# A change to a kernel

A Trainium2 kernel in raw Bass. Each change is traced through the code before it is run; then its result is given, and at the end why.

## The inputs

From the reference program:

~~~python
D_MODEL = 1024
BATCH = 1
SEQ = 256
DEPTH = 1
HEAD_DIM = 64
BRANCH_WIDTH = D_MODEL // 2
N_BRANCH = 3
CONV_WIDTH = BRANCH_WIDTH
CONV_K = 3
FOX_HEADS = BRANCH_WIDTH // HEAD_DIM
SWA_HEADS = BRANCH_WIDTH // HEAD_DIM
SWA_KV_HEADS = 2
SWA_GROUP = SWA_HEADS // SWA_KV_HEADS
WINDOW = 128
BLOCK = 128
N_BUCKETS = 32
MAX_DISTANCE = WINDOW
MEM_LEN = 256
X_HEADS = 4
X_HEAD_DIM = D_MODEL // X_HEADS
_FF_RAW = -(-8 * D_MODEL // 3)
D_FF = -(-_FF_RAW // 256) * 256
IN_COLS = (3 * CONV_WIDTH + 3 * FOX_HEADS * HEAD_DIM + FOX_HEADS
           + (SWA_HEADS + 2 * SWA_KV_HEADS) * HEAD_DIM + N_BRANCH * D_MODEL)
RMS_EPS = 1e-6
NEG_INF = -1e30
HG_HEADS = 8
HG_KEY_DIM = 128
HG_VAL_DIM = D_MODEL // HG_HEADS
HG_KEY = HG_HEADS * HG_KEY_DIM
HG_VAL = HG_HEADS * HG_VAL_DIM
HG_CHUNK = 64
SG_GROUPS = 8
SG_GROUP_DIM = 64
SG_WIDTH = SG_GROUPS * SG_GROUP_DIM
SG_CHUNK = 128
FFN_HIDDEN = ((8 * D_MODEL // 3 + 255) // 256) * 256
PLE_DIM = 256
EPS = 1e-6
def setup_inputs(seed=0):
    out = dict(first_inputs(seed))
    for name, value in second_inputs(seed + 1).items():
        if name != "x":
            out[name + "_2"] = value
    return out
def setup_inputs(seed=0):
    import zlib
    import numpy as np
    out = dict(_drawn_inputs(seed))
    spreads = {}
    factors = {'sink': 7.578,
     'xattn_norm_g': 4.187,
     'mem_norm_g': 2.726,
     'hg_norm_2': 2.713,
     'sg_ln_g_2': 2.677,
     'sg_ln_b_2': 5.68}
    for name, (base, spread) in spreads.items():
        noise = np.random.default_rng([zlib.crc32(name.encode()), seed]).standard_normal(out[name].shape)
        drawn = base * np.exp(spread * noise) if base else spread * noise
        out[name] = jnp.asarray(drawn.astype(out[name].dtype))
    for name, factor in factors.items():
        out[name] = (out[name] * factor).astype(out[name].dtype)
    return out
~~~

## The kernel

This version passes the check below. Parts that the changes do not touch are left out, as marked.

~~~python
import numpy as np
import concourse.bass as bass
from concourse import mybir
F32 = mybir.dt.float32
F32R = mybir.dt.float32r
U8 = mybir.dt.uint8
ALU = mybir.AluOpType
ACT = mybir.ActivationFunctionType
X_AXIS = mybir.AxisListType.X
P = 128
T = 256
EPS = 1e-6
NEG = -1e30
KB = 1024
BASE = 16896
UNIT = 2048
RAW = 3
SPLIT = 3
PIECES = 11
# ... lines 20 to 25 stand in the diff
G_AT = {}
for _name, _n in G_ROWS:
    G_AT[_name] = sum(n for x, n in G_ROWS[:[g[0] for g in G_ROWS].index(_name)])
G_N = sum(n for _, n in G_ROWS)
def constants():
# ... lines 31 to 57 left out
        self.sem, self.n, self.at = nc.alloc_semaphore(name), 0, {}
        self.counted = False
    def up(self, what):
        self.n += 1
        assert self.at.get(what, self.n) == self.n, what
        self.at[what] = self.n
        return self.sem, 1
    def on(self, what):
        return self.sem, self.at[what] if self.counted else 1
# ... lines 67 to 69 left out
    def then_inc(self, *_):
        return self
# ... lines 72 to 76 left out
def build(nc, d, out):
    def at(name, shape, dt, kb):
        return nc.alloc_sbuf_tensor_at(name, shape, dt, offset=BASE + int(kb * KB))
    def pair(name, nk, kb):
        two = at(name, [P, 2, nk, T], F32R, kb)
        return two[:, 0], two[:, 1], two
    def sem(name):
        return nc.alloc_semaphore(name)
    raw = [at(f"raw{i}", [P, UNIT], F32, 8 * i) for i in range(RAW)]
    whi = [at(f"whi{i}", [P, UNIT], F32R, 24 + 8 * i) for i in range(SPLIT)]
    wlo = [at(f"wlo{i}", [P, UNIT], F32R, 48 + 8 * i) for i in range(SPLIT)]
    HA = pair("ha", 8, 72)
    GC = at("gc", [P, P], F32, 88)
    ident = at("ident", [P, P], F32, 88.5)
    ones = at("ones", [P, P], F32, 89)
# ... lines 92 to 94 left out
    Rm = at("rm", [P, T], F32, 93)
# ... lines 96 to 99 left out
    X = at("xres", [P, 8, T], F32, 96)
# ... lines 101 to 131 left out
    nsq = at("nsq", [P, 8, T], F32, 164)
    nh = at("nh", [P, 8, T], F32, 174)
# ... lines 134 to 137 left out
    PR = pair("pr", 22, 104)
    silu = [at(f"silu{i}", [P, 2, T], F32, 148 + 2 * i) for i in range(4)]
    prod = [at(f"prod{i}", [P, 2, T], F32, 156 + 2 * i) for i in range(4)]
# ... lines 141 to 164 left out
    gb = at("gb", [P, 8, T], F32, 180)
    AO = (at("ao_hi", [P, 8, T], F32R, 188), at("ao_lo", [P, 8, T], F32R, 196))
    npre = at("npre", [P, 8, T], F32, 182)
    R2 = at("r2", [P, T], F32, 206)
    h2 = at("h2", [P, 8, T], F32, 164)
# ... lines 170 to 182 stand in the diff
    fb = sc[0:16, 16:17]
    sel = sc[0:16, 40:64]
    lbc = sc[:, 100:116]
    lbm = sc[:, 116:132]
    omb = sc[:, 132:148]
# ... lines 188 to 191 left out
    banks = [nc.alloc_psum_tensor(f"ps{i}", [P, 1024], F32) for i in range(4)]
# ... lines 193 to 196 left out
    def split_sums(s):
        two = banks[s][:, :].rearrange("p (m u t) -> p m u t", u=2, t=T)
        return two[:, :, 0, :], two[:, :, 1, :]
    def wide(ap):
        return ap.rearrange("p (m t) -> p m t", t=T)
    def rows4(R, nm=4):
        return R[:, :].unsqueeze(1).broadcast_to([P, nm, T])
    def g_col(name, k):
        return GC[:, G_AT[name] + k:G_AT[name] + k + 1]
# ... lines 206 to 210 left out
    s_raw = [sem(f"ld_raw{i}") for i in range(RAW)]
    signals = []
    def signal(name):
        signals.append(Signal(nc, name))
        return signals[-1]
    unit_done, half_done = signal("pe_unit"), signal("pe_half")
    pe_turn, pe_sum, pe_score, pe_val = (signal(f"pe_{n}") for n in ("turn", "sum", "score", "value"))
    hi_done, a_split, a_evac, a_stat, a_soft, a_mix = (signal(f"act_{n}") for n in (
        "hi", "split", "evac", "stat", "soft", "mix"))
# ... lines 220 to 229 stand in the diff
    def rows_in(nk):
        return lambda r: r.rearrange("p (k n) -> p k n", k=nk)
    def cols(w, c0, n, nk_total, step=None):
        step = step or UNIT // n
        view = w.rearrange("(k p) n -> p k n", p=P)
        got = []
        for k0 in range(0, nk_total, step):
            nk = min(step, nk_total - k0)
            got.append((unit_of([(rows_in(nk), view[:, k0:k0 + nk, c0:c0 + n])], nk, n), k0, nk))
        return got
    def cols2(w, c0a, c0b, nk_total):
        view = w.rearrange("(k p) n -> p k n", p=P)
        got = ([], [])
        for k0 in range(0, nk_total, 4):
            for c, g in ((c0a, got[0]), (c0b, got[1])):
                g.append((unit_of([(rows_in(4), view[:, k0:k0 + 4, c:c + 512])], 4, 512), k0, 4))
        return list(got)
    def flat(name):
        return d[name].rearrange("a k n -> (a k) n")
# ... lines 249 to 256 left out
    for k0 in (0, 4):
        parts = []
        for kk in range(4):
# ... lines 260 to 275 left out
    U["mk0"], U["mk1"] = (cols(w_kv, 512 * i, 512, 8) for i in range(2))
    U["xq0"], U["xq1"] = (cols(flat("w_xq"), 512 * i, 512, 8) for i in range(2))
    U["mv0"], U["mv1"] = (cols(w_kv, 1024 + 512 * i, 512, 8) for i in range(2))
    U["xo0"], U["xo1"] = cols2(flat("w_xo"), 0, 512, 8)
    def ffn_units(b, gate, up, down):
        for i in range(PIECES):
# ... lines 282 to 287 stand in the diff
        U[f"ff{i}"], U[f"fb{i}"] = cols(w2, 1024 + 512 * i, 512, 8), cols(w2, 2048 + 512 * i, 512, 8)
    gate_units(0)
    U["hq0"] = cols(w2, 0, 512, 8)
    U["zv"], U["zu"] = cols(w2, 5632, 512, 8), cols(w2, 5120, 512, 8)
    for i in range(2):
        U[f"zi{i}"] = cols(w2, 3072 + 512 * i, 512, 8)
# ... lines 294 to 296 left out
    U["zg1"] = cols(w2, 4608, 512, 8)
    for i in range(2):
        U[f"gb{i}"] = cols(w2, 7168 + 512 * i, 512, 8)
    for i in range(2):
        U[f"wb{i}"] = cols(flat("w_b_2"), 512 * i, 512, 4)
# ... lines 302 to 311 stand in the diff
            return 0
        units_b = U["hq0"][0][0] + 2 <= n < U["pg0"][0][0]
# ... lines 314 to 320 stand in the diff
        return half_done.on((name, 0)) if j == 0 else whole(name)
    LEVEL = [0] + LEVELS + [128]
    def halves(ap, h):
        w = ap.rearrange("p m (b u h) -> p (m b) u h", u=2, h=h)
        return w[:, :, 0, :], w[:, :, 1, :]
    heads = [("fox", h) for h in range(8)] + [("swa", h) for h in (0, 4, 1, 5, 2, 6, 3, 7)]
    def sync(e):
        def fetch(n):
            if n >= len(units):
                return
            if n >= RAW:
                e.wait_ge(*lo_dve.on(n - RAW))
                if pool_part(n - RAW):
                    e.wait_ge(*lo_pool.on(n - RAW))
            parts, nk, ncol = units[n]
            for where, src in parts:
                e.dma_start(where(raw[n % RAW][:, 0:nk * ncol]), src).then_inc(s_raw[n % RAW], 16)
        def fetch_for(*names):
            for name in names:
                for u, _, _ in U[name]:
                    fetch(u + 2 + RAW)
# ... lines 342 to 349 left out
        for name, n in G_ROWS[2:]:
            src = d[name]
            src = src.rearrange("a b n -> (a b) n") if len(src.shape) == 3 else src
            src = src.rearrange("a (k p) -> (a k) p", p=P) if len(src.shape) == 2 else src.rearrange(
                "(k p) -> k p", p=P)
            e.dma_start(g_tm[G_AT[name]:G_AT[name] + n, :], src).then_inc(s_g, 16)
# ... lines 356 to 362 left out
        for i, (u, _, _) in enumerate(U["fq"]):
# ... lines 364 to 376 left out
        e.wait_ge(*v_split.on(("y", 15)))
# ... lines 378 to 385 left out
        def gating_loads():
            e.wait_ge(*v_split.on(("ox", 3)))
# ... lines 388 to 393 left out
        def ffn(b):
            for i in range(PIECES):
                fetch_for(f"{b}g{i}", f"{b}u{i}")
                if b == "a" and i == 0:
# ... lines 398 to 403 stand in the diff
        for k in range(2):
# ... lines 405 to 415 stand in the diff
                k0 = 4 * i + 2 * j
                e.wait_ge(*a_evac.on(("y", i, j)))
                e.dma_start(ov[:, :, k0 * P:k0 * P + T], y_tm[:, :, k0 * P:k0 * P + T]).then_inc(s_out, 16)
        e.wait_ge(s_out, 64)
    def fetch_for_pair(e, fetch, name, k):
        for i in range(2):
            fetch(U[f"{name}{i}"][k][0] + 2 + RAW)
    def tensor(e):
        def weights(n):
            parts, nk, ncol = units[n]
            _, h, l = slots(n)
            view = "p (k n) -> p k n"
            return h.rearrange(view, k=nk), l.rearrange(view, k=nk)
        def arrived(n):
            e.wait_ge(*lo_dve.on(n))
            if pool_part(n):
                e.wait_ge(*lo_pool.on(n))
        def unit(name, i, H, s, ready=None, free=None, K=8, nm=4, width=P, off=0):
            n, k0, nk = U[name][i]
            wh, wl = weights(n)
            hi_x, lo_x = H[0], H[1]
            ps = banks[s]
            if free is not None:
                e.wait_ge(*free)
            arrived(n)
            tiles = [(m, kk) for kk in range(nk) for m in range(nm)]
            if k0 + nk == K:
                tiles.sort()
            last_wait = None
            for at_, (m, kk) in enumerate(tiles):
                k = k0 + kk
                if ready is not None and ready(k) != last_wait and m == 0:
                    last_wait = ready(k)
                    e.wait_ge(*last_wait)
                for j, (a, b) in enumerate(((wh, hi_x), (wh, lo_x), (wl, hi_x))):
                    mm = e.matmul(ps[0:width, m * T:(m + 1) * T], a[:, kk, m * width:(m + 1) * width], b[:, off + k, :],
                                  start=k == 0 and j == 0 and m % 2 == 0, stop=k == K - 1 and j == 2,
                                  skip_group_check=True)
                if at_ == len(tiles) - 1:
# ... lines 455 to 478 stand in the diff
                unit(name, i, H, s, ready, free if i == 0 else None, K, **kw)
                if between is not None:
                    between(i)
        def both(names, H, ss, ready=None, frees=(None, None), between=None, K=8, **kw):
            for i in range(len(U[names[0]])):
                for g in range(2):
                    unit(names[g], i, H, ss[g], ready, frees[g] if i == 0 else None, K, **kw)
                    if between is not None:
                        between(2 * i + g)
        def unit_tm(name, i, H, s, free=None, ncol=512):
            n, k0, nk = U[name][i]
            wh, wl = weights(n)
            if free is not None:
                e.wait_ge(*free)
# ... lines 493 to 499 left out
            mm.then_inc(*unit_done.up(("unit", n)))
        def turn(name, src, s, g, free):
            if free is not None:
                e.wait_ge(*free)
            for k in range(4):
# ... lines 505 to 507 left out
                if k % 2:
                    mm.then_inc(*pe_turn.up((name, g, k // 2)))
        def rows_of(name, s, free):
            e.wait_ge(*free)
            for t_ in range(2):
                e.wait_ge(*v_stat.on(("diag", name, t_)))
                mm = e.matmul(banks[s][:, t_ * P:(t_ + 1) * P], ones[:, :], n_tm[:, 0, t_ * P:(t_ + 1) * P],
                              start=t_ == 0, stop=True, skip_group_check=True)
            mm.then_inc(*pe_sum.up(f"rows {name}"))
        def column_sums(name, buf, s, free, n, ready):
            e.wait_ge(*free)
            for k in range(n):
                if k % 2 == 0:
# ... lines 521 to 526 stand in the diff
        e.wait_ge(*v_stat.on("constants"))
        keep_busy(8)
        e.wait_ge(s_g0, 32)
        e.wait_ge(s_id, 16)
        e.transpose(banks[3][:, 512:528], g_tm[0:16, :], ident[0:16, 0:16]).then_inc(*pe_turn.up("gains a"))
# ... lines 532 to 536 left out
        n, _, _ = U["fq"][0]
        wh, wl = weights(n)
        e.wait_ge(*a_split.on(("x", 0)))
        e.wait_ge(*hi_done.on(n))
        for j, (a, b) in enumerate(((wh, HA[0]), (wh, HA[1]), (wl, HA[0]))):
            if j == 1:
                e.wait_ge(*v_split.on(("x", 0)))
# ... lines 544 to 549 left out
        mm.then_inc(*unit_done.up(("unit", n)))
# ... lines 551 to 555 left out
        e.matmul(banks[3][0:8, 0:384], relb, small[:, 0:384], start=True, stop=True).then_inc(*pe_sum.up("rel"))
# ... lines 557 to 561 left out
        e.transpose(banks[3][:, 512:512 + G_N], g_tm[0:G_N, :], ident[0:G_N, 0:G_N]).then_inc(*pe_turn.up("gains b"))
# ... lines 563 to 631 left out
        n, _, _ = U["skv"][0]
        wh, wl = weights(n)
# ... lines 634 to 672 left out
        def h_ready(name):
            return lambda k: v_split.on((name, k // 2))
# ... lines 675 to 694 left out
        def x_values(h):
# ... lines 696 to 698 left out
            if h == 2:
                e.wait_ge(*v_split.on(("ox", 0)))
# ... lines 701 to 713 left out
        e.wait_ge(*a_stat.on(("ln", "xattn")))
# ... lines 715 to 730 left out
        unit("xo0", 0, OX, 1, ox_ready, a_evac.on(("mv0", 1)))
        x_values(3)
        unit("xo1", 0, OX, 0, ox_ready, a_evac.on(("mv1", 1)))
        unit("xo0", 1, OX, 1, ox_ready)
        unit("xo1", 1, OX, 0, ox_ready)
# ... lines 736 to 743 stand in the diff
                    for g in range(8):
                        mm = e.transpose(banks[2][:, g * P:(g + 1) * P], ws[:, g, :], ident[:, :])
                    mm.then_inc(*pe_turn.up("ws"))
                if i == 0:
                    column_sums(name, nsq, sums_bank, sums_free, 2, lambda k: v_stat.on(("fold", name)))
# ... lines 749 to 755 left out
        for i in range(4):
            free = (v_evac.on("ag9"), v_evac.on("au9"), v_stat.on(("ad", 0)), v_stat.on(("ad", 1)))[i]
            piece(f"ad{i}", PR, i % 2, (lambda k: v_split.on(("prod a", k // 2))) if i == 0 else None, free, K=22)
        def mix_scores(i, n):
            h, b = LEVEL[n], n % 2
            Q_ = q if h == 0 else Qt[b]
            if h == 0:
                e.wait_ge(*v_mix.on(("q", i)))
                e.wait_ge(*v_mix.on(("k0", i)))
            else:
                e.wait_ge(*(a_mix.on(("k1", i)) if h == 1 else a_mix.on(("kup", i, n))))
                e.wait_ge(*v_mix.on(("qt", i, n)))
            for w in range(2):
                wq_ = 1 - w if h == 128 else w
                if n >= 1:
                    e.wait_ge(*mix_taken(i, n - 1, w))
                elif i == 1:
                    e.wait_ge(*mix_taken(0, 8, w))
# ... lines 774 to 776 left out
                mm.then_inc(*pe_score.up(("mix", i, n, w)))
# ... lines 778 to 830 left out
        e.wait_ge(*a_mix.on(("ln", 0, 1)))
# ... lines 832 to 837 left out
        mm.then_inc(*pe_sum.up("spatial"))
# ... lines 839 to 845 left out
        linear("ga1", HA, 1, None, v_evac.on("wb1"), lambda i: mixer(1, 9 + i))
        def ao_ready(k):
            return v_split.on(("ao", k // 4, k % 4 // 2))
        unit("wa0", 0, AO, 0, ao_ready, a_stat.on(("tanh", "ga0")))
        mixer(1, 11)
# ... lines 851 to 858 stand in the diff
            for t_ in range(2):
# ... lines 860 to 881 stand in the diff
            for j in range(2):
                k0 = 4 * i + 2 * j
                e.wait_ge(*v_stat.on(("out", i, j)))
                for t_ in range(2):
# ... lines 886 to 888 left out
                mm.then_inc(*pe_turn.up(("out", i, j)))
    def x_out(h):
        return Sb[h // 2] if h % 2 else Ob
    def mix_taken(i, n, w):
        h = LEVEL[n]
        return a_mix.on(("am", i, n, w)) if h in (0, 64, 128) else v_mix.on(("am", i, n, w))
    def scalar(e):
        def hi(n):
            if n >= len(units):
# ... lines 898 to 905 stand in the diff
                for u, _, _ in U[name]:
                    hi(u + 2)
        def tables(name):
            e.preload_act_table_set(name)
        def scaled_hi(name, H_, g, src2, gain):
            for k in range(2):
                mm = e.activation(H_[0][:, 2 * g + k, :], src2(k), ACT.Copy, scale=gain(2 * g + k))
            mm.then_inc(*a_split.up((name, g)))
        def norm_hi(name, H_, gname, s, g, js=(0, 1)):
            for j in js:
                e.wait_ge(*pe_turn.on((name, g, j)))
                scaled_hi(name, H_, 2 * g + j, lambda k: banks[s][:, (2 * j + k) * T:(2 * j + k + 1) * T],
                          lambda c: g_col(gname, c))
        def rs_tm(name, src, col):
            for t_ in range(2):
                e.activation(n_tm[:, t_, :], src[:, t_, :], ACT.Square,
                             accum_out=sc[:, col + t_:col + t_ + 1]).then_inc(*a_stat.up(("square", name, t_)))
            e.wait_ge(*a_stat.on(("square", name, 1)))
            e.activation(sc[:, col:col + 2], sc[:, col:col + 2], ACT.Ln, bias=epsc,
                         scale=1.0 / 1024).then_inc(*a_stat.up(("ln", name)))
            e.wait_ge(*a_stat.on(("ln", name)))
            e.activation(sc[:, col:col + 2], sc[:, col:col + 2], ACT.Exp, bias=zero,
                         scale=-0.5).then_inc(*a_stat.up(("rs", name)))
        def evac_tm(name, s, dst, col=None):
            e.wait_ge(*whole(name))
            for t_ in range(2):
                e.activation(dst(t_), banks[s][:, t_ * 512:t_ * 512 + 512], ACT.Copy,
                             scale=1.0 if col is None else sc[:, col + t_:col + t_ + 1]).then_inc(*a_evac.up((name, t_)))
        def squares(name, src, buf, ready, scale_of=None):
            for g in range(4):
                e.wait_ge(*ready(g))
                if scale_of is None:
                    mm = e.activation(buf[:, 2 * g:2 * g + 2, :], src[:, 2 * g:2 * g + 2, :], ACT.Square)
                else:
                    for k in (2 * g, 2 * g + 1):
                        mm = e.activation(buf[:, k, :], src[:, k, :], ACT.Square, scale=scale_of(k))
                mm.then_inc(*a_stat.up(("sq", name, g)))
        def inverse_root(name, R, src, ready, scale=1.0 / 1024, bias=epsc):
# ... lines 944 to 947 left out
        for name, n in G_ROWS[:2]:
            src = d[name].rearrange("a (k p) -> (a k) p", p=P)
# ... lines 950 to 1246 left out
        for k, (u, _, _) in enumerate(U["zu"]):
# ... lines 1248 to 1293 left out
        e.activation(BO[0][:, :, :], bo[:, :, :], ACT.Copy).then_inc(*a_split.up("bo"))
        tanh_zg(1)
        def tanh_gate(name, gi, s):
            e.wait_ge(*whole(name))
            e.activation(gi, wide(banks[s][:, :]), ACT.Tanh, bias=zero, scale=0.5).then_inc(*a_stat.up(("tanh", name)))
        for i in range(2):
            for k, (u, _, _) in enumerate(U[f"gb{i}"]):
                slot(u, 1, 1 + 2 * i + k)
            e.wait_ge(*(v_split.on("bo") if i == 0 else v_mix.on(("zg", 1))))
# ... lines 1303 to 1305 left out
        for k, (u, _, _) in enumerate(U["ga0"]):
# ... lines 1307 to 1317 left out
        hi(U["wa0"][1][0] + 2)
        hi(U["wa1"][1][0] + 2)
        for i in range(2):
            for j in range(2):
                k0 = 4 * i + 2 * j
# ... lines 1323 to 1360 stand in the diff
            for j in range(2):
                e.wait_ge(*half(f"pg{i}", j))
                e.activation(tg[i][:, 2 * j:2 * j + 2, :], banks[s][:, 512 * j:512 * j + 512], ACT.Tanh, bias=zero,
                             scale=0.5).then_inc(*a_stat.up(("tg", i, j)))
        def turn_out(i, s):
            for j in range(2):
                k0 = 4 * i + 2 * j
                e.wait_ge(*pe_turn.on(("out", i, j)))
                e.activation(y_tm[:, :, k0 * P:k0 * P + T],
                             banks[s][:, 512 * j:512 * j + 512].rearrange("p (t n) -> p t n", t=2),
                             ACT.Copy).then_inc(*a_evac.up(("y", i, j)))
# ... lines 1372 to 1375 left out
    def hi_for_pair(hi, name):
        for k in range(2):
            for i in range(2):
                hi(U[f"{name}{i}"][k][0] + 2)
    def vector(e):
        def lo(n):
            if n >= len(units):
                return
            r, h, l = slots(n)
            w = slice(pool_part(n), units[n][1] * units[n][2])
            e.wait_ge(*hi_done.on(n))
            e.tensor_tensor(l[:, w], r[:, w], h[:, w].bitcast(F32), ALU.subtract).then_inc(*lo_dve.up(n))
        def lo_for(*names):
            for name in names:
                for u, _, _ in U[name]:
                    lo(u + 2)
        def scaled_lo(name, H_, g, src2, gain):
            e.wait_ge(*a_split.on((name, g)))
            for k in range(2):
                mm = e.scalar_tensor_tensor(out=H_[1][:, 2 * g + k, :], in0=src2(k), scalar=gain(2 * g + k),
                                            in1=H_[0][:, 2 * g + k, :].bitcast(F32), op0=ALU.mult, op1=ALU.subtract)
            mm.then_inc(*v_split.up((name, g)))
        def norm_lo(name, H_, gname, s, g, js=(0, 1)):
# ... lines 1399 to 1401 left out
        def split_lo(what, hi, lo_, src, scale=1.0):
            e.wait_ge(*a_split.on(what))
            if scale == 1.0:
                e.tensor_tensor(lo_, src, hi.bitcast(F32), ALU.subtract).then_inc(*v_split.up(what))
            else:
                e.scalar_tensor_tensor(out=lo_, in0=src, scalar=scale, in1=hi.bitcast(F32), op0=ALU.mult,
                                       op1=ALU.subtract).then_inc(*v_split.up(what))
# ... lines 1409 to 1416 left out
        def evac(name, s, dst, R, scale=None, mark=True):
# ... lines 1418 to 1428 left out
            e.tensor_tensor(buf[:, 0:2, :], buf[:, 0:2, :], buf[:, 2:4, :], ALU.add).then_inc(*v_stat.up(("fold", name)))
# ... lines 1430 to 1603 left out
        def add_half(name, linear, s, i, gain, bias_ready=None):
# ... lines 1605 to 1697 left out
        e.tensor_tensor(gg, GC[:, G_AT["final_norm_g"]:G_AT["final_norm_g"] + 8],
                        GC[:, G_AT["norm_mix_pre_2"]:G_AT["norm_mix_pre_2"] + 8], ALU.mult).then_inc(*v_stat.up("gg"))
        e.wait_ge(*v_stat.on("gg"))
        def fold_in(g):
            for name, buf in (("final", nsq), ("pre", npre)):
                e.wait_ge(*a_stat.on(("sq", name, g)))
                if g >= 2:
                    e.wait_ge(*v_stat.on(("fold", name, g - 1)))
                e.tensor_tensor(buf[:, 0:2, :], buf[:, 0:2, :], buf[:, 2 * g:2 * g + 2, :], ALU.add).then_inc(
                    *v_stat.up(("folded", name) if g == 3 else ("fold", name, g)))
# ... lines 1708 to 1765 left out
                e.tensor_tensor(Kt[0][:, :, :], kf[:, :, :], kb[:, :, :], ALU.add).then_inc(*v_mix.up(("k0", i)))
# ... lines 1767 to 1861 left out
        e.wait_ge(*pe_sum.on("spatial"))
# ... lines 1863 to 1868 left out
        e.wait_ge(*a_evac.on("zu"))
# ... lines 1870 to 1882 left out
        for i in range(2):
            name, gi = f"wb{i}", gb[:, 4 * i:4 * i + 4, :]
            slot(U[name][0][0], 1, 5 + i)
            e.wait_ge(*whole(name))
# ... lines 1887 to 1889 left out
        for k, (u, _, _) in enumerate(U["ga0"]):
            slot(u, 1, 7 + k)
        lo(U["ga1"][0][0] + 2)
        mix_scores(1, 8)
        lo(U["ga1"][1][0] + 2)
# ... lines 1895 to 1904 stand in the diff
            e.wait_ge(*a_stat.on(("tanh", f"ga{i}")))
            e.wait_ge(*v_evac.on(f"wb{i}"))
            for j in range(2):
                r_, k0 = slice(2 * j, 2 * j + 2), 4 * i + 2 * j
                e.wait_ge(*half(f"wa{i}", j))
                e.scalar_tensor_tensor(out=mtmp[i][:, r_, :], in0=ga[:, k0:k0 + 2, :], scalar=1.0,
                                       in1=wide(banks[i][:, 512 * j:512 * j + 512]), op0=ALU.add,
                                       op1=ALU.mult).then_inc(*v_evac.up(("wa", i, j)))
                e.wait_ge(*v_evac.on(("wa", i, j)))
# ... lines 1914 to 1945 stand in the diff
                k0 = 4 * i + 2 * j
                g_ = tg[i][:, 2 * j:2 * j + 2, :]
                e.wait_ge(*a_stat.on(("tg", i, j)))
                e.wait_ge(*a_evac.on(("pp", i)))
                e.scalar_tensor_tensor(out=g_, in0=g_, scalar=1.0, in1=pp[:, k0:k0 + 2, :], op0=ALU.add,
                                       op1=ALU.mult).then_inc(*v_stat.up(("gated", i, j)))
                e.wait_ge(*v_stat.on(("gated", i, j)))
                e.tensor_tensor(X[:, k0:k0 + 2, :], X[:, k0:k0 + 2, :], g_, ALU.add).then_inc(*v_stat.up(("out", i, j)))
    def lo_for_pair(lo, name):
        for k in range(2):
            for i in range(2):
                lo(U[f"{name}{i}"][k][0] + 2)
    def gpsimd(e):
        def lo(n):
            c = pool_part(n) if n < len(units) else 0
            if c:
                r, h, l = slots(n)
                e.wait_ge(*hi_done.on(n))
                e.tensor_tensor(l[:, 0:c], r[:, 0:c], h[:, 0:c].bitcast(F32), ALU.subtract).then_inc(*lo_pool.up(n))
# ... lines 1965 to 1969 left out
        def mixer(i, n):
# ... lines 1971 to 1974 left out
            if n == 1:
                e.wait_ge(*a_mix.on(("log k", i, 1)))
                e.wait_ge(*v_mix.on(("in ready", i)))
# ... lines 1978 to 1985 left out
        for i, steps in enumerate(((("zv", 1), ("zu", 0), ("zu", 1), ("zi0", 0), ("zi0", 1), ("zi1", 0), ("zi1", 1)),
                                   (("gb0", 0), ("gb0", 1), ("gb1", 0), ("gb1", 1), ("wb0", 0), ("wb1", 0), ("ga0", 0)))):
            for n, (name, k) in enumerate(steps):
                before = U[name][k][0] + 1
# ... lines 1990 to 1999 left out
    with nc.Block() as block:
        @block.sync
        def _(e):
            sync(e)
        @block.tensor
        def _(e):
# ... lines 2006 to 2036 left out
~~~

## The check

Each version is built for the chip and then run in the instruction-level simulator with its race detector on. The run must end, and the outputs must be finite and agree with the reference within bounds. A version can fail by a data race, a semaphore race, a deadlock, NaN or inf, wrong values, a read of memory that it has not written, or a refusal by the build. The simulator fills memory that was never written with NaN and refuses most reads of bytes that still belong to an earlier tile. The race detector takes semaphore waits and drains, with what follows from them, as order. Queue order serves between TensorE's matmuls and transposes, except in the row-tile case below; on another engine it does not order a compute instruction's write after an earlier compute instruction's read, whatever the distance. It also counts as data races, when nothing orders them, two engines on one PSUM bank and 32-partition quadrant, reads included; two matmuls from different row tiles of one tiling mode into one bank and quadrant; and two Pool instructions in which different Q7 cores both read or both write the same 16 partitions, the cores being counted from each operand's start partition. A wait on an engine's compute instruction covers its earlier compute instructions. Most reads of SBUF or PSUM bytes last written under another tensor's name are refused, padding included.

## Change 1, to the kernel above

~~~diff
--- before.py
+++ after.py
@@ -20,6 +20,7 @@
 POOL_A = 0.3
 POOL_B = 0.33
 LEVELS = [1, 2, 4, 8, 16, 32, 64]
+ROW_BLOCKS = [(0, 1), (1, 1), (2, 2), (4, 2), (6, 2)]
 G_ROWS = [("mem_norm_g", 8), ("mix_norm_g", 8), ("xattn_norm_g", 8), ("ffn_norm_g", 8), ("final_norm_g", 8),
           ("norm_mix_pre_2", 8), ("norm_mix_post_2", 8), ("norm_ffn_pre_2", 8), ("norm_ffn_post_2", 8),
           ("hg_norm_2", 8), ("conv_w", 12), ("lb_gamma_fwd_2", 8), ("lb_gamma_bwd_2", 8)]
@@ -170,13 +171,14 @@
     ho = at("ho", [P, 4, T], F32, 140)
     hs = at("hs", [P, 4, T], F32, 144)
     hr = at("hr", [P, 4, T], F32, 148)
-    ML = (at("ml_hi", [P, 8, T], F32R, 104), at("ml_lo", [P, 8, T], F32R, 112))
+    ML = pair("ml", 8, 104)
     mtmp = [at(f"mtmp{i}", [P, 4, T], F32, 128 + 4 * i) for i in range(2)]
     mix = at("mix", [P, 8, T], F32, 182)
     p_tm = at("p_tm", [P, 2, 256], F32, 120)
     PL = (at("pl_hi", [P, 2, T], F32R, 192), at("pl_lo", [P, 2, T], F32R, 194))
     tg = [at(f"tg{i}", [P, 4, T], F32, 148 + 4 * i) for i in range(2)]
     pp = at("pp", [P, 8, T], F32, 196)
+    ple_hi, ple_lo = at("ple_hi", [P, 1024], F32R, 148), at("ple_lo", [P, 1024], F32R, 152)
     y_tm = at("y_tm", [P, 2, 1024], F32, 104)
     relb = sc[0:32, 32:40]
     sinkc = sc[:, 8:16]
@@ -220,10 +222,11 @@
     lo_dve, v_split, v_evac, v_stat, v_soft, v_mix = (signal(f"dve_{n}") for n in (
         "lo", "split", "evac", "stat", "soft", "mix"))
     lo_pool, p_mix = signal("pool_lo"), signal("pool_mix")
-    units, U, loaded, fills = [], {}, [], [0] * RAW
+    units, U, loaded, fills, ring = [], {}, [], [0] * RAW, []
     def unit_of(parts, nk, ncol):
         n = len(units)
         units.append((parts, nk, ncol))
+        ring.append(n)
         fills[n % RAW] += 16 * len(parts)
         loaded.append((s_raw[n % RAW], fills[n % RAW]))
         return n
@@ -282,6 +285,11 @@
             U[f"{b}g{i}"], U[f"{b}u{i}"] = (cols(flat(w), 256 * i, 256, 8) for w in (gate, up))
         for i in range(4):
             U[f"{b}d{i}"] = cols(flat(down), 256 * i, 256, 22)
+            if b == "b" and i == 1:
+                ple_unit(1)
+    def ple_unit(i):
+        U[f"ple{i}"] = cols(flat("w_ple_2"), 512 * i, 512, 2)
+        ring.remove(U[f"ple{i}"][0][0])
     ffn_units("a", "w_ffn_gate", "w_ffn_up", "w_ffn_down")
     w2 = flat("w_in_2")
     def gate_units(i):
@@ -302,10 +310,11 @@
     for i in range(2):
         U[f"ga{i}"] = cols(w2, 6144 + 512 * i, 512, 8)
     U["wa0"], U["wa1"] = cols2(flat("w_a_2"), 0, 512, 8)
-    U["wo0"], U["wo1"] = cols2(flat("w_out_2"), 0, 512, 8)
-    U["ple0"] = cols(flat("w_ple_2"), 0, 512, 2)
+    for i in range(4):
+        U[f"wo{i}"] = cols(flat("w_out_2"), 256 * i, 256, 8)
+        if i == 1:
+            ple_unit(0)
     ffn_units("b", "w_gate_2", "w_up_2", "w_down_2")
-    U["ple1"] = cols(flat("w_ple_2"), 512, 512, 2)
     U["pg0"], U["pg1"] = (cols(flat("w_ple_gate_2"), 512 * i, 512, 8) for i in range(2))
     def pool_part(n):
         if n < 2:
@@ -314,7 +323,10 @@
         return int(units[n][1] * units[n][2] * (POOL_B if units_b else POOL_A)) // 64 * 64
     def slots(n):
         size = units[n][1] * units[n][2]
-        return raw[n % RAW][:, 0:size], whi[n % SPLIT][:, 0:size], wlo[n % SPLIT][:, 0:size]
+        if n not in ring:
+            return raw[n % RAW][:, 0:size], ple_hi[:, :], ple_lo[:, :]
+        s = ring.index(n) % SPLIT
+        return raw[n % RAW][:, 0:size], whi[s][:, 0:size], wlo[s][:, 0:size]
     def whole(name):
         return unit_done.on(("unit", U[name][-1][0]))
     def half(name, j):
@@ -398,6 +410,8 @@
                     gating_loads()
             for i in range(4):
                 fetch_for(f"{b}d{i}")
+                if b == "b" and i == 1:
+                    fetch_for("ple1")
         ffn("a")
         fetch_for("ff0", "fb0", "hq0", "zv", "zu", "zi0", "zi1", "zg0", "hq1")
         fetch_for("ff1", "fb1", "zg1", "gb0", "gb1", "wb0", "wb1", "ga0", "ga1")
@@ -405,11 +419,9 @@
             fetch_for_pair(e, fetch, "wa", k)
         e.wait_ge(*v_split.on(("ao", 1, 1)))
         e.dma_start(p_tm[:, :, :], d["p_2"].rearrange("a b (t p) n -> p (a b t) n", p=P)).then_inc(s_p, 16)
-        for k in range(2):
-            fetch_for_pair(e, fetch, "wo", k)
-        fetch_for("ple0")
+        fetch_for("wo0", "wo1", "ple0", "wo2", "wo3")
         ffn("b")
-        fetch_for("ple1", "pg0", "pg1")
+        fetch_for("pg0", "pg1")
         ov = out.rearrange("a (t p) n -> p (a t) n", p=P)
         for i in range(2):
             for j in range(2):
@@ -455,24 +467,28 @@
                     mm.then_inc(*unit_done.up(("unit", n)))
                 elif k == K - 1 and m == 1:
                     mm.then_inc(*half_done.up((name, 0)))
-        def piece(name, H, s, ready=None, free=None, K=8):
+        def piece(name, H, s, ready=None, free=None, K=8, last=False):
             last_wait = None
             for n, k0, nk in U[name]:
                 wh, wl = weights(n)
                 if free is not None and k0 == 0:
                     e.wait_ge(*free)
                 arrived(n)
-                for kk in range(nk):
+                tiles = [(m, kk) for kk in range(nk) for m in range(2)]
+                if last and k0 + nk == K:
+                    tiles.sort()
+                for m, kk in tiles:
                     k = k0 + kk
-                    if ready is not None and ready(k) != last_wait:
+                    if ready is not None and ready(k) != last_wait and m == 0:
                         last_wait = ready(k)
                         e.wait_ge(*last_wait)
-                    for m in range(2):
-                        c, at_ = slice(m * P, (m + 1) * P), 512 * m
-                        e.matmul(banks[s][:, at_:at_ + 512], wh[:, kk, c], H[2][:, :, k, :], start=k == 0, stop=False,
-                                 skip_group_check=True)
-                        mm = e.matmul(banks[s][:, at_ + T:at_ + 512], wl[:, kk, c], H[0][:, k, :], start=False,
-                                      stop=k == K - 1, skip_group_check=True)
+                    c, at_ = slice(m * P, (m + 1) * P), 512 * m
+                    e.matmul(banks[s][:, at_:at_ + 512], wh[:, kk, c], H[2][:, :, k, :], start=k == 0, stop=False,
+                             skip_group_check=True)
+                    mm = e.matmul(banks[s][:, at_ + T:at_ + 512], wl[:, kk, c], H[0][:, k, :], start=False,
+                                  stop=k == K - 1, skip_group_check=True)
+                    if last and m == 0 and k == K - 1:
+                        mm.then_inc(*half_done.up((name, 0)))
                 mm.then_inc(*unit_done.up(("unit", n)))
         def linear(name, H, s, ready=None, free=None, between=None, K=8, **kw):
             for i in range(len(U[name])):
@@ -521,6 +537,53 @@
                     e.wait_ge(*ready(k // 2))
                 mm = e.matmul(banks[s][:, 0:T], ones[:, :], buf[:, k, :], start=k == 0, stop=k == n - 1)
             mm.then_inc(*pe_sum.up(("sums", name)))
+        def paired(names, H, ss, ready, frees):
+            for i in range(2):
+                e.wait_ge(*frees[i])
+                arrived(U[names[i]][0][0])
+            last_wait = None
+            for k in range(8):
+                if ready(k) != last_wait:
+                    last_wait = ready(k)
+                    e.wait_ge(*last_wait)
+                for i in range(2):
+                    n, _, _ = U[names[i]][0]
+                    wh, wl = weights(n)
+                    for m in range(2):
+                        c, at_ = slice(m * P, (m + 1) * P), 512 * m
+                        e.matmul(banks[ss[i]][:, at_:at_ + 512], wh[:, k, c], H[2][:, :, k, :], start=k == 0, stop=False,
+                                 skip_group_check=True)
+                        mm = e.matmul(banks[ss[i]][:, at_ + T:at_ + 512], wl[:, k, c], H[0][:, k, :], start=False,
+                                      stop=k == 7, skip_group_check=True)
+                    if k == 7:
+                        mm.then_inc(*unit_done.up(("unit", n)))
+        def sums_and_ple(name, s, free, i, ps, ready, ple_free):
+            n, _, _ = U[f"ple{i}"][0]
+            wh, wl = weights(n)
+            def summed(k):
+                return e.matmul(banks[s][:, 0:T], ones[:, :], nsq[:, k, :], start=k == 0, stop=k == 7)
+            def part(m):
+                for k in range(2):
+                    for j, (a, b) in enumerate(((wh, PL[0]), (wh, PL[1]), (wl, PL[0]))):
+                        mm = e.matmul(banks[ps][:, m * T:(m + 1) * T], a[:, k, m * P:(m + 1) * P], b[:, k, :],
+                                      start=k == 0 and j == 0 and m % 2 == 0, stop=k == 1 and j == 2,
+                                      skip_group_check=True)
+                return mm
+            e.wait_ge(*free)
+            e.wait_ge(*v_stat.on(("folded", name)))
+            summed(0)
+            summed(1)
+            arrived(n)
+            e.wait_ge(*ready)
+            e.wait_ge(*ple_free)
+            part(0)
+            for k in (6, 7):
+                e.wait_ge(*a_stat.on(("sq", name, k)))
+                mm = summed(k)
+            mm.then_inc(*pe_sum.up(("sums", name)))
+            for m in (1, 2, 3):
+                mm = part(m)
+            mm.then_inc(*unit_done.up(("unit", n)))
         def keep_busy(n):
             for _ in range(n):
                 e.matmul(banks[3][:, 0:P], ones[:, :], ones[:, :], start=True, stop=True)
@@ -736,8 +799,11 @@
         def ffn(b, ss, ready, free_of, sums_bank, sums_free, name):
             for i in range(PIECES):
                 frees = free_of(i)
-                for j, w in enumerate("gu"):
-                    piece(f"{b}{w}{i}", HA, ss[2 * (i % 2) + j], ready if i == 0 else None, frees[j])
+                if i == 0:
+                    paired((f"{b}g0", f"{b}u0"), HA, ss, ready, frees)
+                else:
+                    for j, w in enumerate("gu"):
+                        piece(f"{b}{w}{i}", HA, ss[2 * (i % 2) + j], None, frees[j])
                 if b == "a" and i == 3:
                     e.wait_ge(s_ws, 16)
                     e.wait_ge(*v_evac.on("au2"))
@@ -851,8 +917,8 @@
         unit("wa1", 0, AO, 1, ao_ready, a_stat.on(("tanh", "ga1")))
         unit("wa0", 1, AO, 0, ao_ready)
         unit("wa1", 1, AO, 1, ao_ready)
-        both(("wo0", "wo1"), ML, (2, 3), lambda k: v_split.on(("ml", k // 4, k % 4 // 2)),
-             (mix_taken(1, 8, 0), a_mix.on(("ln", 1, 1))))
+        paired(("wo0", "wo1"), ML, (2, 3), lambda k: v_split.on(("ml", k // 4, k % 4 // 2)),
+               (mix_taken(1, 8, 0), a_mix.on(("ln", 1, 1))))
         e.wait_ge(s_p, 16)
         e.wait_ge(*v_evac.on(("wa", 0, 1)))
         for k in range(2):
@@ -860,22 +926,25 @@
                 mm = e.transpose(banks[0][:, k * T + t_ * P:k * T + t_ * P + P], p_tm[:, t_, k * P:(k + 1) * P],
                                  ident[:, :])
         mm.then_inc(*pe_turn.up("p"))
-        column_sums("post mix", nsq, 1, v_evac.on(("wa", 1, 1)), 8, lambda k: a_stat.on(("sq", "post mix", k)))
-        linear("ple0", (PL[0], PL[1]), 2, lambda k: v_split.on("p"), a_evac.on(("mix", 0, 1)), K=2)
+        piece("wo2", ML, 1, None, v_evac.on(("wa", 1, 1)))
+        piece("wo3", ML, 2, None, v_evac.on(("mix", 0)), last=True)
+        sums_and_ple("post mix", 3, v_evac.on(("mix", 1)), 0, 0, v_split.on("p"), v_split.on("p"))
         def free_b(i):
             if i == 0:
-                return a_stat.on(("ln", "post mix")), a_evac.on(("mix", 1, 1))
+                return v_evac.on(("mix", 2)), a_stat.on(("ln", "post mix"))
             if i == 1:
-                return a_evac.on(("pp", 0)), a_stat.on(("ln", "ffn2"))
+                return v_evac.on(("mix", 3, 1)), a_stat.on(("ln", "ffn2"))
             return v_evac.on(f"bg{i - 2}"), v_evac.on(f"bu{i - 2}")
-        ffn("b", (1, 3, 2, 0), h_ready("wo"), free_b, 0, v_split.on("p"), "ffn2")
+        def x_ready_at(name):
+            return lambda k: v_split.on((name, k if k < 2 else k // 2 + 1))
+        ffn("b", (1, 3, 2, 0), x_ready_at("wo"), free_b, 0, a_evac.on(("pp", 0)), "ffn2")
         for i in range(4):
             free = (v_evac.on("bg9"), v_evac.on("bu9"), v_evac.on(("down", 0)), v_evac.on(("down", 1)))[i]
-            piece(f"bd{i}", PR, (2, 0)[i % 2], (lambda k: v_split.on(("prod b", k // 2))) if i == 0 else None, free, K=22)
-        column_sums("post ffn", nsq, 1, v_evac.on("bg10"), 8, lambda k: a_stat.on(("sq", "post ffn", k)))
-        linear("ple1", (PL[0], PL[1]), 3, None, v_evac.on("bu10"), K=2)
-        linear("pg0", HA, 2, h_ready("bd"), v_evac.on(("down", 2)))
-        linear("pg1", HA, 0, None, v_evac.on(("down", 3)))
+            piece(f"bd{i}", PR, (2, 0)[i % 2], (lambda k: v_split.on(("prod b", k // 2))) if i == 0 else None, free, K=22,
+                  last=i == 3)
+        sums_and_ple("post ffn", 1, v_evac.on("bg10"), 1, 3, v_split.on("p"), v_evac.on("bu10"))
+        linear("pg0", HA, 2, x_ready_at("bd"), v_evac.on(("down", 2)))
+        linear("pg1", HA, 0, None, v_evac.on(("down", 3, 1)))
         for i in range(2):
             s = (1, 3)[i]
             e.wait_ge(*(a_stat.on(("ln", "post ffn")) if i == 0 else a_evac.on(("pp", 1))))
@@ -898,8 +967,10 @@
                 return
             r, h, _ = slots(n)
             e.wait_ge(*loaded[n])
-            if n >= SPLIT:
-                e.wait_ge(*unit_done.on(("unit", n - SPLIT)))
+            if n not in ring:
+                e.wait_ge(*(v_stat.on(("merged2", 1, 1)) if n == U["ple0"][0][0] else v_split.on(("prod b", PIECES - 1))))
+            elif ring.index(n) >= SPLIT:
+                e.wait_ge(*unit_done.on(("unit", ring[ring.index(n) - SPLIT])))
             e.activation(h, r, ACT.Copy).then_inc(*hi_done.up(n))
         def hi_for(*names):
             for name in names:
@@ -1323,38 +1394,55 @@
                 e.wait_ge(*v_stat.on(("merged2", i, j)))
                 e.activation(ML[0][:, k0:k0 + 2, :], mtmp[i][:, 2 * j:2 * j + 2, :], ACT.Copy,
                              scale=0.5).then_inc(*a_split.up(("ml", i, j)))
-        def evac_mix(name, src, s, i):
-            for j in range(2):
-                e.wait_ge(*half(src, j))
-                e.activation(mix[:, 4 * i + 2 * j:4 * i + 2 * j + 2, :], banks[s][:, 512 * j:512 * j + 512],
-                             ACT.Copy).then_inc(*a_evac.up((name, i, j)))
-        hi_for_pair(hi, "wo")
-        evac_mix("mix", "wo0", 2, 0)
-        evac_mix("mix", "wo1", 3, 1)
-        e.wait_ge(*pe_turn.on("p"))
-        e.activation(PL[0][:, :, :], wide(banks[0][:, 0:512]), ACT.Copy).then_inc(*a_split.up("p"))
-        def add_normed(name, split_name, ready, s, n, gain):
-            squares(name, mix, nsq, ready)
-            hi(n)
+        def evac_pieces(name, square_name, piece, ss, before):
+            def square(k, n=2):
+                e.wait_ge(*v_evac.on((name, k // 2) if k < 6 else (name, 3, k - 6)))
+                e.activation(nsq[:, k:k + n, :], mix[:, k:k + n, :], ACT.Square).then_inc(
+                    *a_stat.up(("sq", square_name, k if n == 1 else k // 2)))
+            for g in range(3):
+                before(g)
+                if g:
+                    square(2 * g - 2)
+                e.wait_ge(*whole(f"{piece}{g}"))
+                e.activation(mix[:, 2 * g:2 * g + 2, :], split_sums(ss[g])[1], ACT.Copy).then_inc(*a_evac.up((name, g)))
+            square(4)
+            before(3)
+            for m in range(2):
+                e.wait_ge(*(half_done.on((f"{piece}3", 0)) if m == 0 else whole(f"{piece}3")))
+                e.activation(mix[:, 6 + m, :], split_sums(ss[3])[1][:, m, :], ACT.Copy).then_inc(*a_evac.up((name, 3, m)))
+            for m in range(2):
+                square(6 + m, 1)
+        def wo_before(g):
+            if g == 0:
+                hi_for("wo0", "wo1")
+            elif g == 1:
+                hi(U["ple0"][0][0] + 2)
+                e.wait_ge(*pe_turn.on("p"))
+                e.activation(PL[0][:, :, :], wide(banks[0][:, 0:512]), ACT.Copy).then_inc(*a_split.up("p"))
+            else:
+                hi_for(f"wo{g}")
+        def bd_before(g):
+            if g == 2:
+                hi(U["ple1"][0][0] + 2)
+            hi_for(f"bd{g}")
+            if g == 0:
+                tables("natural_log_exp_and_others")
+        def add_normed(name, split_name, s, gain):
             inverse_root(name, Rm[:, :], banks[s][:, 0:T], pe_sum.on(("sums", name)))
-            for g in range(4):
+            for g, (k, n) in enumerate(ROW_BLOCKS):
                 e.wait_ge(*v_stat.on((split_name, g)))
-                scaled_hi(split_name, HA, g, lambda k: X[:, 2 * g + k, :], gain)
+                for k_ in range(k, k + n):
+                    mm = e.activation(HA[0][:, k_, :], X[:, k_, :], ACT.Copy, scale=gain(k_))
+                mm.then_inc(*a_split.up((split_name, g)))
         def ple(i, s):
             e.wait_ge(*whole(f"ple{i}"))
             e.activation(pp[:, 4 * i:4 * i + 4, :], banks[s][:, :], ACT.Copy, scale=0.5).then_inc(*a_evac.up(("pp", i)))
-        add_normed("post mix", "wo", lambda g: a_evac.on(("mix", g // 2, g % 2)), 1, U["ple0"][0][0] + 2,
-                   lambda c: g_col("norm_ffn_pre_2", c))
-        ple(0, 2)
-        ffn("b", "ffn2", lambda g: v_stat.on(("wo", g)), 0, (1, 3, 2, 0))
-        for g in range(4):
-            hi_for(f"bd{g}")
-            if g == 0:
-                tables("natural_log_exp_and_others")
-            e.wait_ge(*whole(f"bd{g}"))
-            e.activation(mix[:, 2 * g:2 * g + 2, :], split_sums((2, 0)[g % 2])[1], ACT.Copy).then_inc(
-                *a_evac.up(("down", g)))
-        add_normed("post ffn", "bd", lambda g: v_evac.on(("down", g)), 1, U["ple1"][0][0] + 2, lambda c: 1.0)
+        evac_pieces("mix", "post mix", "wo", (2, 3, 1, 2), wo_before)
+        add_normed("post mix", "wo", 3, lambda c: g_col("norm_ffn_pre_2", c))
+        ple(0, 0)
+        ffn("b", "ffn2", lambda g: v_stat.on(("wo", g + 1)), 0, (1, 3, 2, 0))
+        evac_pieces("down", "post ffn", "bd", (2, 0, 2, 0), bd_before)
+        add_normed("post ffn", "bd", 1, lambda c: 1.0)
         ple(1, 3)
         hi_for("pg0")
         def gate_out(i, s):
@@ -1895,10 +1983,6 @@
         lo(U["wa0"][0][0] + 2)
         mix_out(1)
         lo(U["wa1"][0][0] + 2)
-        for k in range(8):
-            mm = e.scalar_tensor_tensor(out=X[:, k, :], in0=X[:, k, :], scalar=g_col("final_norm_g", k), in1=Rm[:, :],
-                                        op0=ALU.mult, op1=ALU.mult)
-        mm.then_inc(*v_stat.up("x2"))
         lo(U["wa0"][1][0] + 2)
         lo(U["wa1"][1][0] + 2)
         for i in range(2):
@@ -1914,32 +1998,74 @@
                 e.tensor_tensor(mtmp[i][:, r_, :], mtmp[i][:, r_, :], gb[:, k0:k0 + 2, :],
                                 ALU.add).then_inc(*v_stat.up(("merged2", i, j)))
                 split_lo(("ml", i, j), ML[0][:, k0:k0 + 2, :], ML[1][:, k0:k0 + 2, :], mtmp[i][:, r_, :], 0.5)
-        lo_for_pair(lo, "wo")
-        split_lo("p", PL[0][:, :, :], PL[1][:, :, :], wide(banks[0][:, 0:512]))
-        def add_normed(name, split_name, gname, n, gain):
-            lo(n)
+        def add_pieces(name, square_name, piece, ss, before):
+            def fold_in(g):
+                e.wait_ge(*a_stat.on(("sq", square_name, g)))
+                if g == 2:
+                    e.wait_ge(*v_stat.on(("fold", square_name)))
+                e.tensor_tensor(nsq[:, 0:2, :], nsq[:, 0:2, :], nsq[:, 2 * g:2 * g + 2, :], ALU.add).then_inc(
+                    *v_stat.up(("folded" if g == 2 else "fold", square_name)))
+            for g in range(3):
+                before(g)
+                if g == 2:
+                    fold_in(1)
+                m_ = mix[:, 2 * g:2 * g + 2, :]
+                e.wait_ge(*a_evac.on((name, g)))
+                e.tensor_tensor(m_, split_sums(ss[g])[0], m_, ALU.add).then_inc(*v_evac.up((name, g)))
+            fold_in(2)
+            before(3)
+            for m in range(2):
+                m_ = mix[:, 6 + m, :]
+                e.wait_ge(*a_evac.on((name, 3, m)))
+                e.tensor_tensor(m_, split_sums(ss[3])[0][:, m, :], m_, ALU.add).then_inc(*v_evac.up((name, 3, m)))
+        def x_normed(ks):
+            for k in ks:
+                mm = e.scalar_tensor_tensor(out=X[:, k, :], in0=X[:, k, :], scalar=g_col("final_norm_g", k), in1=Rm[:, :],
+                                            op0=ALU.mult, op1=ALU.mult)
+            return mm
+        def wo_before(g):
+            if g == 0:
+                lo(U["wo0"][0][0] + 2)
+                x_normed(range(0, 4))
+                lo(U["wo1"][0][0] + 2)
+                x_normed(range(4, 8)).then_inc(*v_stat.up("x2"))
+            elif g == 1:
+                split_lo("p", PL[0][:, :, :], PL[1][:, :, :], wide(banks[0][:, 0:512]))
+                lo(U["ple0"][0][0] + 2)
+            else:
+                lo_for(f"wo{g}")
+        def bd_before(g):
+            if g == 2:
+                lo(U["ple1"][0][0] + 2)
+            lo_for(f"bd{g}")
+        def add_normed(name, split_name, gname, gain):
             e.wait_ge(*a_stat.on(("r", name)))
-            for g in range(4):
-                for k in (2 * g, 2 * g + 1):
+            def normed(g):
+                k0, n = ROW_BLOCKS[g]
+                for k in range(k0, k0 + n):
                     mm = e.scalar_tensor_tensor(out=nh[:, k, :], in0=mix[:, k, :], scalar=g_col(gname, k), in1=Rm[:, :],
                                                 op0=ALU.mult, op1=ALU.mult)
                 mm.then_inc(*v_stat.up(("nh", name, g)))
+            if name == "post mix":
+                e.wait_ge(*v_stat.on("x2"))
+            normed(0)
+            for g, (k, n) in enumerate(ROW_BLOCKS):
                 e.wait_ge(*v_stat.on(("nh", name, g)))
-                x_ = X[:, 2 * g:2 * g + 2, :]
-                e.tensor_tensor(x_, x_, nh[:, 2 * g:2 * g + 2, :], ALU.add).then_inc(*v_stat.up((split_name, g)))
-                if g:
-                    e.wait_ge(*v_stat.on((split_name, g - 1)))
-                    scaled_lo(split_name, HA, g - 1, lambda k: X[:, 2 * g - 2 + k, :], gain)
-            e.wait_ge(*v_stat.on((split_name, 3)))
-            scaled_lo(split_name, HA, 3, lambda k: X[:, 6 + k, :], gain)
-        add_normed("post mix", "wo", "norm_mix_post_2", U["ple0"][0][0] + 2, lambda c: g_col("norm_ffn_pre_2", c))
+                x_ = X[:, k:k + n, :]
+                e.tensor_tensor(x_, x_, nh[:, k:k + n, :], ALU.add).then_inc(*v_stat.up((split_name, g)))
+                if g + 1 < len(ROW_BLOCKS):
+                    normed(g + 1)
+                e.wait_ge(*v_stat.on((split_name, g)))
+                e.wait_ge(*a_split.on((split_name, g)))
+                for k_ in range(k, k + n):
+                    mm = e.scalar_tensor_tensor(out=HA[1][:, k_, :], in0=X[:, k_, :], scalar=gain(k_),
+                                                in1=HA[0][:, k_, :].bitcast(F32), op0=ALU.mult, op1=ALU.subtract)
+                mm.then_inc(*v_split.up((split_name, g)))
+        add_pieces("mix", "post mix", "wo", (2, 3, 1, 2), wo_before)
+        add_normed("post mix", "wo", "norm_mix_post_2", lambda c: g_col("norm_ffn_pre_2", c))
         ffn("b", "ffn2", (1, 3, 2, 0))
-        for g in range(4):
-            lo_for(f"bd{g}")
-            m_ = mix[:, 2 * g:2 * g + 2, :]
-            e.wait_ge(*a_evac.on(("down", g)))
-            e.tensor_tensor(m_, split_sums((2, 0)[g % 2])[0], m_, ALU.add).then_inc(*v_evac.up(("down", g)))
-        add_normed("post ffn", "bd", "norm_ffn_post_2", U["ple1"][0][0] + 2, lambda c: 1.0)
+        add_pieces("down", "post ffn", "bd", (2, 0, 2, 0), bd_before)
+        add_normed("post ffn", "bd", "norm_ffn_post_2", lambda c: 1.0)
         lo_for("pg0")
         for i in range(2):
             for j in range(2):
~~~

### Trace

1. The diff in order.
 - ROW_BLOCKS splits rows 0..7 as 0, 1, 2-3, 4-5, 6-7. ML becomes one pair at 104..120. ple_hi and ple_lo are new at 148..152 and 152..156.
 - `ring` lists the units that share whi/wlo; the ple units leave it. Unit order becomes wo0, wo1, ple0, wo2, wo3, with ple1 between bd1 and bd2. `slots`, `hi` and the fetches follow.
 - PE: `piece` gains `last`; `paired` and `sums_and_ple` are new; the banks and frees after wa change; piece 0 of both ffns uses `paired`.
 - ACT and DVE: `evac_pieces` and `add_pieces` replace the mix and down evacuations; x2 moves later; norms run over ROW_BLOCKS.

2. Does each engine visit units in one order? Call wa's units a..a+3: wo0=a+4, wo1=a+5, ple0=a+6, wo2=a+7, wo3=a+8, bg0=a+9, bu0=a+10. ACT's printed `hi(U["wa1"][1][0] + 2)` is a+5. Then `wo_before(0)` gives a+6 and a+7, g=1 gives a+8, g=2 a+9, g=3 a+10. DVE's lo calls follow the same sequence. Sync fetches a+9..a+13 from `"wo0", "wo1", "ple0", "wo2", "wo3"`, following wa's a+5..a+8. No unit is skipped or repeated.

3. Ring slots at ple0: hi(a+7) waits for three back in the ring a+3, a+4, a+5, a+7, so for a+3, which is wa1's last unit. hi(a+8) waits for wo0 and hi(a+9) for wo1. Each has been queued on PE before ACT needs it. In bd, let bd0=b0..b2, bd1=b3..b5, ple1=b6, bd2=b7..b9, bd3=b10..b12. At ACT's before(1), b5, b6, b7 wait for b2, the last prod split, and b3. Before(2) gives b8..b11, waiting for b4, b5, b7, b8. b7 on PE needs `v_evac ("down", 0)`, which DVE issues before its before(2), and lo(b7), issued in before(1). Before(3) gives b12, pg0's two units, waiting for b9, b10, b11. b10 needs ("down",1), already issued. No cycle.

4. Do the cross waits of the two evacuation loops lock? ACT g=1 squares rows 0-1 after v_evac(name,0); DVE adds 0 before that loop trip ends. DVE g=2 waits for sq 1, which ACT issues after before(2) and needs only add 1. DVE's fold_in(2) waits for square(4), which needs add 2, issued just before. ACT then goes to before(3), whose bu0 needs the load behind lo(a+7), done in DVE's before(0). Last trip: the two halves of piece 3, then squares 6 and 7, all on already issued work. It proceeds.

5. ple_hi/ple_lo share 148..156 with silu, tg and hr. hi(ple0) waits for merged2 (1,1), after mix_out(1) on DVE; the other tenants there are in omitted lines. silu for ffn b follows bg0 on PE, thus after ple0's matmuls. hi(ple1) waits for `v_split ("prod b", 10)`, past the DVE work on silu. Pool and DVE fill ple_lo after hi_done, which covers ACT's earlier silu writes. tg is written after pg0, behind ple1 on PE. PR spans 104 to 148 exactly, 2·22·256·4 = 45056 bytes. Each new name is written in full (1024 columns: Pool 320, DVE 704) before PE reads.

6. PSUM banks. banks[s] is 4 KiB, two hardware banks. wo0/wo1 sit in 2/3; p in 0 behind ("wa",0,1); wo2 in 1 behind ("wa",1,1); wo3 in 2 behind v_evac ("mix",0), DVE's last read. Sums go to 3 behind ("mix",1), ple0 to 0 behind v_split p. Then bg0 in 1 waits ("mix",2), bu0 in 3 waits the Ln that reads the sums, bg1 in 2 waits ("mix",3,1), ffn2 sums in 0 wait pp 0, and bu1 in 0 waits ln ffn2. At the end sums are in 1 after bg10, ple1 in 3 after bu10, pg0 in 2 after ("down",2), pg1 in 0 after ("down",3,1). All match.

7. Does `last` let ACT read while PE writes? Tiles are sorted by m, so m=0 ends in columns 0..511 and m=1 writes 512..1023, another 2 KiB bank. ACT's copy of m=0, then DVE's add, stay in the first. ACT's copy of m=1 meets DVE's add of m=0 in different banks. The collision does not occur.

8. Accumulation flags. The Trainium skill's PSUM page says a first_mm clears the bits of its 2 KiB bank over the written quadrants. In `sums_and_ple` the open sum is in banks[3] and part(0) in banks[0] (banks[1] and banks[3] the second time), so neither clears the other. Parts m=0 and m=2 start a bank; m=1 and m=3 find clear bits and overwrite. `paired` starts each half at k=0. Values stay right.

9. Sum contents: rows 2-3 and 4-5 are folded into 0-1, then rows 0, 1, 6, 7 are summed. fold 1 waits sq 1, and that wait covers sq 0. "folded" precedes summed(0), and sq 6 and 7 are waited singly. All eight rows are counted once.

10. x2 moved past the merge: is Rm still the final norm's? ACT's next printed write of Rm is inverse_root "post mix", which waits the sums, which wait "folded", issued by DVE after x_normed. `add_normed` waits x2 before X is read. Ordered.

11. HA readiness. `x_ready_at` maps k=0,1 to blocks 0,1, k=2,3 to 2, 4,5 to 3, 6,7 to 4, the ROW_BLOCKS numbering. squares ffn2 waits ("wo", g+1), the block that completes rows 2g and 2g+1. DVE's low half waits both X's stat and a_split. pg0's sorted second unit waits on m=0 for every k. Correct.

12. mix at 182 overlaps gb and AO. ACT writes it after whole wo0, which needs all of ml (gb read) and follows wa on PE (AO read). PL at 192 comes after p's transpose, likewise behind wa. nsq's first square now comes after add 0, itself after whole wo0; h2's readers are partly in omitted lines, but wo0 already needs the whole merge.

13. `paired` in ffn a waits both frees before any matmul and does not test None; free_of(0) for a is in omitted lines. The unit order puts ag0 and au0 right after xo's last units, with hi/lo two ahead, so no printed line makes au0 wait on ag0.

14. Operands: DVE adds take one PSUM input each, ACT outputs go to SBUF, and PE stationary slices are 128 wide. Signal keys such as ("mix",3,m) and sq 6, 7 are unique per signal. The riskiest access is ACT's hi(ple1) over silu, closed by the "prod b" wait. No fault stands; the forecast is a pass, with the omitted tenants of 148..156 and ffn a's frees as residual risk.

Verdict before the run: it passes the check (chance of passing: 83 in 100).

### Result

The version passed the check. It also gave the right result on a Trainium2 chip.

## Why change 1 passed

A near version deadlocked:

~~~text
DeadlockException: Deadlock detected!
simulate(): machine quiescent with 18 timeline(s) still parked — deadlock:
  core 0 I-10006: parked on SemWait { wait: SyncWait { sync_type: semaphore, id: 123, ant_name: Some("ld_raw1"), wait_mode: sem_ge_imm, wait_value: Some(1008), wait_reg: None }, receive_overhead_ns: 4 }
  core 0 I-11691: parked on SemWait { wait: SyncWait { sync_type: semaphore, id: 131, ant_name: Some("act_hi"), wait_mode: sem_ge_imm, wait_value: Some(166), wait_reg: None }, receive_overhead_ns: 7 }
[cut]
~~~

From that version to this one:

~~~diff
--- before.py
+++ after.py
@@ -1423,9 +1423,9 @@
                 hi_for(f"wo{g}")
         def bd_before(g):
+            if g == 2:
+                hi(U["ple1"][0][0] + 2)
             hi_for(f"bd{g}")
             if g == 0:
                 tables("natural_log_exp_and_others")
-            elif g == 2:
-                hi(U["ple1"][0][0] + 2)
         def add_normed(name, split_name, s, gain):
             inverse_root(name, Rm[:, :], banks[s][:, 0:T], pe_sum.on(("sums", name)))
@@ -2036,7 +2036,7 @@
                 lo_for(f"wo{g}")
         def bd_before(g):
-            lo_for(f"bd{g}")
             if g == 2:
                 lo(U["ple1"][0][0] + 2)
+            lo_for(f"bd{g}")
         def add_normed(name, split_name, gname, gain):
             e.wait_ge(*a_stat.on(("r", name)))
~~~

The easiest place to break was the order in which the weight units go through the three raw slots once `ple1` sits between `bd1` and `bd2`. Call `bd0` b0..b2, `bd1` b3..b5, `ple1` b6, `bd2` b7..b9, `bd3` b10..b12. `hi` and `lo` run two units ahead, so `ple1` stands for b8 and `bd2` for b9, b10, b11. In this version `bd_before(2)` does `hi(U["ple1"][0][0] + 2)` before `hi_for(f"bd{g}")`, and the DVE has the same order, giving b8, b9, b10, b11.

The near version ran b9, b10, b11 and then b8 on both engines. With `RAW = 3`, b11 reuses b8's raw buffer. The fetch of b11 first does `e.wait_ge(*lo_dve.on(n - RAW))`, for b8. That `lo` needs `hi_done` of b8, which ACT would issue only after `hi(b11)`, and `hi(b11)` begins with `e.wait_ge(*loaded[n])`. That is a cycle. The message fits: a wait on `ld_raw1` for 1008 is likely ACT in `hi(b11)`, and the wait on `act_hi` for 166 is likely an engine waiting for that unit's high part. It names neither engine nor unit. The deciding rule comes from the code: a raw slot's reload waits for the unit three before it.

The trace in hindsight. Step 3 decided it: it derived b8..b11 for ACT's `before(2)` and the ring waits on b4, b5, b7 and b8, which recount correctly. It tested only the whi/wlo ring there. The raw reload of b11 behind `lo` of b8, which deadlocked the near version, was not followed, nor was DVE's order at that point; step 2 did such a check for the `wo` units only. Step 14 named `hi(ple1)` over `silu` as the riskiest access instead.

Steps 5, 12 and 13 rested partly on left-out lines: other tenants of 148..156, readers of `h2`, and ffn a's `free_of`. The simulator pass settles those doubts for the simulator, and the chip's right result is reported separately.

To carry over. When a unit is inserted into a stream that engines run two units ahead through `RAW = 3` raw buffers, list each engine's unit numbers around the insertion and check that every one comes before the unit three later whose load waits for it.
